# A change to a kernel

A Trainium2 kernel in Tile for eight cores. Each change is traced through the code before it is run; then its result is given, and at the end why.

## The inputs

From the reference program:

~~~python
D_MODEL = 2048
BATCH = 1
SEQ = 1024
DEPTH = 1
D_MIX = D_MODEL
D_BRANCH = D_MIX // 4
RWKV_HEAD = 64
RWKV_HEADS = D_BRANCH // RWKV_HEAD
RWKV_LORA_W = 64
RWKV_LORA_A = 64
RWKV_GN_EPS = 64e-5
ATT_HEAD = 64
ATT_Q_HEADS = D_BRANCH // ATT_HEAD
ATT_KV_HEADS = 2
ATT_GROUP = ATT_Q_HEADS // ATT_KV_HEADS
WINDOW = 128
ATT_BLOCK = WINDOW
NEG_INF = -1e30
POOL_WINDOWS = (2, 4, 8, 16)
POOL_GROUPS = len(POOL_WINDOWS)
POOL_CH = D_BRANCH // POOL_GROUPS
SGU_CHUNK = 128
SGU_GROUPS = 4
SGU_CH = D_BRANCH // SGU_GROUPS
LN_EPS = 1e-5
NORM_EPS = 1e-6
A_COLS = 3 * D_BRANCH + RWKV_LORA_W + RWKV_LORA_A
B_COLS = D_BRANCH + 2 * ATT_KV_HEADS * ATT_HEAD
C_COLS = D_BRANCH
D_COLS = 2 * D_BRANCH
G_COLS = D_MIX
D_IN = A_COLS + B_COLS + C_COLS + D_COLS + G_COLS
SPLITS = (A_COLS, A_COLS + B_COLS, A_COLS + B_COLS + C_COLS, A_COLS + B_COLS + C_COLS + D_COLS)
kernel_name = 'hybrid_parallel_rwkv7_swa_pool_sgu'
_first_inputs = setup_float32
~~~

The reference program's inputs, by name, type and shape, before any split over the cores:

~~~text
x: bfloat16 [1, 1024, 2048]
pre_norm_w: bfloat16 [1, 2048]
post_norm_w: bfloat16 [1, 2048]
w_in: bfloat16 [1, 2048, 6016]
shift_mu: bfloat16 [1, 1664]
rwkv_w0: bfloat16 [1, 512]
rwkv_w_up: bfloat16 [1, 64, 512]
rwkv_a0: bfloat16 [1, 512]
rwkv_a_up: bfloat16 [1, 64, 512]
rwkv_k_k: bfloat16 [1, 512]
rwkv_k_a: bfloat16 [1, 512]
rwkv_r_k: bfloat16 [1, 8, 64]
rwkv_ln_w: bfloat16 [1, 512]
rwkv_ln_b: bfloat16 [1, 512]
attn_sinks: bfloat16 [1, 8]
pool_w: bfloat16 [1, 4, 128, 128]
pool_scale: bfloat16 [1, 512]
sgu_norm_w: bfloat16 [1, 512]
sgu_w: bfloat16 [1, 4, 128, 128]
sgu_b: bfloat16 [1, 4, 128]
w_out: bfloat16 [1, 2048, 2048]
~~~

## The kernel

This version passes the check below. Parts that the changes do not touch are left out, as marked.

~~~python
import numpy as np
import ml_dtypes
import concourse.bass as bass
from concourse import mybir
BF = mybir.dt.bfloat16
F32 = mybir.dt.float32
I32 = mybir.dt.int32
OP = mybir.AluOpType
AF = mybir.ActivationFunctionType
AX = mybir.AxisListType
MUL, ADD, SUB, MAX = OP.mult, OP.add, OP.subtract, OP.max
GROUPS = [list(range(8))]
H = slice(64, 128)
LO = slice(0, 64)
T = 1024
ORDERED = {mybir.EngineType.PE, mybir.EngineType.Pool, mybir.EngineType.SP, mybir.EngineType.DVE, mybir.EngineType.Activation}
CW = float(np.exp(-0.5))
class Clock:
# ... lines 19 to 27 left out
    def where(ap):
        es = mybir.dt.size(ap.dtype) if hasattr(mybir.dt, "size") else (4 if ap.dtype in (F32, I32) else 2)
        dims = list(ap.ap)
        try:
            st, n = int(dims[0][0]), int(dims[0][1])
# ... lines 33 to 76 left out
    def run(self, gens):
        live = [[g, None] for g in gens]
        while live:
            now = self.t["T"]
            best, when = None, 1e7
            for th in live:
                r = th[1]() if th[1] else 0.0
                if r <= now + 0.02:
                    best, when = th, now
                    break
                if r < when:
                    best, when = th, r
            assert best is not None, "no stage can go on"
            self.t["T"] = max(now, when)
            try:
                best[1] = next(best[0])
            except StopIteration:
                live.remove(best)
# ... lines 95 to 144 left out
def kernel(tc, ins, outs):
    nc = tc.nc
    clk = Clock()
    V, S, P, PE = Eng(nc.vector, "V", clk), Eng(nc.scalar, "A", clk), Eng(nc.gpsimd, "P", clk), Eng(nc.tensor, "T", clk)
# ... lines 149 to 158 left out
    with tc.manual_schedule(engines=ORDERED), pool_ctx as pool, wk_ctx as wk, mm_ctx as pmm, pk_ctx as pwk, \
# ... lines 160 to 162 left out
        def wt(shape, dt, tag):
            return wk.tile(shape, dt, name=tag, tag=tag)
# ... lines 165 to 167 left out
        banks = [pmm.tile([128, 512], F32, name=f"mm{i}") for i in range(4)]
        def on(*aps):
            return lambda: max(clk.ready(a) for a in aps)
        def eng(keys, *aps, slack=0.8):
            return lambda: max([clk.t[k] - slack for k in keys] + [clk.ready(a) for a in aps])
        def flag(*names):
            return lambda: max(flags.get(n, 1e8) for n in names)
        def both(*cs):
            return lambda: max(c() for c in cs)
        def mark(name, dt=0.0):
            flags[name] = max(clk.t.values()) + dt if dt else 0.0
# ... lines 179 to 183 left out
        def give(i):
            free[i] = clk.touch.get(banks[i][:].tensor.name, 0.0) + clk.LAT
# ... lines 186 to 190 left out
        arena = tl([128, 16384], BF, "arena")
# ... lines 192 to 197 left out
        ident = cns[:, 0:128]
        prew_b = tl([128, 16], BF, "prew_b")
        magic = tl([128, 4], F32, "magic")
# ... lines 201 to 209 left out
        wc = arena[:, 14336:16384].rearrange("p (a n) -> p a n", a=16)
# ... lines 211 to 215 left out
        def hold(dst, src):
            V.tensor_copy(out=dst, in_=src)
# ... lines 218 to 252 left out
        sk_b = tl([128, 1], BF, "sk_b")
# ... lines 254 to 257 left out
        sink = tl([128, 1], F32, "sink")
        nsink = tl([128, 1], F32, "nsink")
# ... lines 260 to 270 left out
        def rsqrt(dst, v, n, tag):
            a = wt([128, n], F32, "rsq_a" + tag)
            V.tensor_scalar(out=a[:].bitcast(I32), in0=v.bitcast(I32), scalar1=1, scalar2=None,
                            op0=OP.arith_shift_right)
            V.tensor_tensor(out=dst.bitcast(I32), in0=magic[:, 0:n], in1=a[:].bitcast(I32), op=SUB)
            for _ in range(2):
                yield eng("V", dst)
                V.tensor_tensor(out=a[:], in0=dst, in1=dst, op=MUL)
                V.scalar_tensor_tensor(out=a[:], in0=a[:], scalar=-0.5, in1=v, op0=MUL, op1=MUL)
                V.scalar_tensor_tensor(out=dst, in0=a[:], scalar=1.5, in1=dst, op0=ADD, op1=MUL)
        def rsqrt1(dst, v):
            a = wt([128, 2], F32, "rsq_1")
            V.tensor_scalar(out=a[:, 0:1].bitcast(I32), in0=v.bitcast(I32), scalar1=1, scalar2=None, op0=OP.arith_shift_right)
            V.tensor_tensor(out=dst.bitcast(I32), in0=magic[:, 0:1], in1=a[:, 0:1].bitcast(I32), op=SUB)
            V.tensor_scalar(out=a[:, 1:2], in0=v, scalar1=-0.5, scalar2=None, op0=MUL)
            for _ in range(2):
                V.tensor_scalar(out=a[:, 0:1], in0=dst, scalar1=a[:, 1:2], scalar2=dst, op0=MUL, op1=MUL)
                V.tensor_scalar(out=dst, in0=a[:, 0:1], scalar1=1.5, scalar2=dst, op0=ADD, op1=MUL)
        hq = tl([128, 8, 4, 4, 128], BF, "hq")
        hT = [arena[:, 12288 + 512 * i:12800 + 512 * i].rearrange("p (a n) -> p a n", a=4) for i in range(4)]
# ... lines 291 to 298 left out
        P.memset(loT[:, 0:2], 0.0)
        P.memset(kAll[H], 0.0)
        ssq = tl([128, 2], F32, "ssq")
        junk = arena[:, 4096:5120]
        act(out=junk[:], in_=x_own[:, 0:1024], func=AF.Square, accum_out=ssq[:, 0:1])
        junk2 = arena[:, 5120:6144]
        V.scalar_tensor_tensor(out=junk2[:], in0=x_own[:, 1024:2048], scalar=1.0, in1=x_own[:, 1024:2048],
                               op0=MUL, op1=MUL, accum_out=ssq[:, 1:2])
        ms = tl([128, 1], F32, "ms")
        V.tensor_scalar(out=ms[:], in0=ssq[:, 0:1], scalar1=ssq[:, 1:2], scalar2=2048e-6, op0=ADD, op1=ADD)
        rx = tl([128, 1], F32, "rx")
        rsqrt1(rx[:], ms[:])
        xs = arena[:, 2048:4096]
# ... lines 312 to 314 left out
        V.tensor_scalar(out=prew[:], in0=prew_b[:], scalar1=float(np.sqrt(2048.0)), scalar2=None, op0=MUL)
        for i in range(4):
            pt = ps((128, 4, 128), BF)
            for a in range(4):
                PE.transpose(out=pt[:, a, :], in_=xs[:, (4 * i + a) * 128:(4 * i + a + 1) * 128], identity=ident)
            if i % 2 == 0:
                V.tensor_tensor(out=hT[i][:], in0=pt[:],
                                in1=prew[:, 4 * i:4 * i + 4].unsqueeze(2).to_broadcast([128, 4, 128]), op=MUL)
            else:
                for a in range(4):
                    act(out=hT[i][:, a, :], in_=pt[:, a, :], func=AF.Copy, scale=prew[:, 4 * i + a:4 * i + a + 1])
        junk_ps = ps()
        for _ in range(9):
            PE.matmul(junk_ps[:], lhsT=ident, rhs=xs[:, 0:512], start=True, stop=True)
        shared = [hq[:], loT[:], kAll[:], vAll[:]] + [t[:] for t in st_rx + ba_rx + cd_rx + os_rx]
        with tc.collective(replica_groups=GROUPS, shared_outs=shared, sems=18) as cc:
# ... lines 331 to 334 left out
            for i in range(4):
                inc = bcast(hq[:, :, i], hT[i][:], sem[i], repeat="R p a f -> S p R a f")
                cc.wait_inc(sem[i], inc, acquire=[hq[:, :, i]])
            hold(wlo[0:1, 0, 0:1], hT[2][0:1, 0, 0:1])
            SY.dma_start(out=wlo[:], in_=w_in[:, :, 1536:1664])
            param_math()
            def lora():
# ... lines 342 to 345 left out
                S.copy(out=lo_s[:], in_=plo[:])
                loV = loT[:, 2:2 + T].rearrange("p (r f) -> p r f", r=8)
                i1 = bcast(loV, lo_s[:], sem[4], repeat="R p f -> S p R f")
                cc.wait_inc(sem[4], i1, acquire=[loV])
                hold(wkv[0:1, 0, 0:1], lo_s[0:1, 0:1])
            AR = tl([128, 2, 4, 2, 128], BF, "AR")
            P.memset(AR[LO, 0], 0.0)
            P.memset(AR[H, 1], 0.0)
            rmask = tl([128, 512], F32, "rmask")
            P.memset(rmask[:], 1.0)
            P.memset(rmask[:].rearrange("p (c t) -> p c t", c=4)[:, :, 0:1], 0.0)
            mz = tl([128, 3, 514], BF, "mz")
            P.memset(mz[H, :, 0:2], 0.0)
            qz = [tl([128, 512], BF, f"qz{p}") for p in range(2)]
            P.memset(qz[0][H], 0.0)
            P.memset(qz[1][H], 0.0)
            TM = tl([128, 8 * 192 + 64], BF, "TM")
            P.memset(TM[:, 1536:1600], 0.0)
            MT = tl([128, 8 * 64 + 64], BF, "MT")
            P.memset(MT[:], 0.0)
            S_all = tl([128, 8, 64], BF, "S_all")
            P.memset(S_all[:], 0.0)
            QS = tl([128, 1024], BF, "QS")
            P.memset(QS[H], 0.0)
            vn = tl([128, 64 + 4 * 64], BF, "vn")
            P.memset(vn[:, 0:64], 0.0)
            ones_b = tl([64, 512], BF, "ones_b")
            P.memset(ones_b[:], 1.0)
            cs = tl([64, 16 + T], F32, "cs")
            P.memset(cs[:, 0:16], 0.0)
# ... lines 376 to 380 left out
            par_rows = {0: H, 1: LO}
            z1 = tl([128, 3, 512], BF, "z1")
            def evac_z(i, p, src, eng):
                rows = src[1]
                for dst, sc in ((z1[par_rows[p], i, :], hp[rows, 4 + i:5 + i]), (mz[par_rows[p], i, 1:513], par[rows, i:i + 1])):
                    if eng is S:
                        act(out=dst, in_=src[0], func=AF.Copy, scale=sc)
                    else:
                        V.tensor_scalar(out=dst, in0=src[0], scalar1=sc, scalar2=None, op0=MUL)
            a_rk, a_qv = banks[0:2], banks[2:4]
            def first(ws, q):
                for a_, w_, p_ in ws:
                    for k in range(4 * q, 4 * q + 4):
                        mmk(a_, w_, k, p_)
            f_rk = [(a_rk[p], wg["rk"], p) for p in range(2)]
            f_qv = [(a_qv[p], wg["qv"], p) for p in range(2)]
            def own_kv():
# ... lines 398 to 401 left out
                k_s = kvs[LO, 0:1024].rearrange("p (a n) -> p a n", a=8)
                for g in range(2):
                    S.copy(out=k_s[:, 4 * g:4 * g + 4, :], in_=pk_[64 * g:64 * g + 64, :].unsqueeze(1).to_broadcast([64, 4, 128]))
# ... lines 405 to 408 left out
                V.tensor_copy(out=v_s[:].rearrange("p (g s) f -> p g s f", g=2),
                              in_=pv_[:].rearrange("p (g f) -> p g f", g=2).unsqueeze(2).to_broadcast([128, 2, 4, 64]))
                kV = kAll[LO]
                vV = vAll[:].rearrange("p (r f) -> p r f", r=8)
                i2 = bcast(kV, k_s[:], sem[5], rearrange="R p S f -> S p R f")
                cc.wait_inc(sem[5], i2, acquire=[kV])
                i3 = bcast(vV, v_s[:], sem[6], rearrange="R p S f -> S p R f")
# ... lines 416 to 423 left out
            wload(wg["cd"][:, :, 0:64], 3968 + 1024, 64)
            wload(wg["cd"][:, :, 64:128], 3968 + 1536, 64)
            wcsel = bass.ds((pid // 2) * 128 + 2432, 128)
            SY.dma_start(out=wc[:], in_=w_in[:, :, wcsel])
# ... lines 428 to 431 left out
            wload(wg["cu"][:, :, 64:128], 2944, 64)
            SY.dma_start(out=sk_b[:], in_=ins["attn_sinks"][0, bass.ds(pid, 1)].partition_broadcast(128))
# ... lines 434 to 442 left out
            SY.dma_start(out=sgb[H], in_=ins["sgu_b"][0, 0].partition_broadcast(64))
# ... lines 444 to 446 left out
            def composite():
                V.scalar_tensor_tensor(out=plw[:], in0=plw[:], scalar=0.5, in1=psb[:], op0=MUL, op1=MUL)
                wcT = wt([128, 16, 128], BF, "big4")
                for i in range(2):
                    bk = yield from take()
                    pt = bfv(bk).rearrange("p (a n) -> p a n", a=8)
# ... lines 453 to 459 stand in the diff
                    give(bk)
                for i in range(2):
                    bk = yield from take()
                    yield on(wcT[:, 8 * i:8 * i + 8, :])
                    pt = banks[bk][:].rearrange("p (a n) -> p a n", a=8)
                    for a in range(8):
                        PE.matmul(pt[:, a, :], lhsT=wcT[:, 8 * i + a, :], rhs=plw[:], start=True, stop=True)
                    yield eng("A", pt)
                    S.copy(out=wg["cu"][:, 8 * i:8 * i + 8, 0:64], in_=pt[:])
                    give(bk)
            def out_params():
                V.tensor_copy(out=rk2[LO, 1:2], in_=rk2[H, 0:1])
                V.tensor_scalar(out=par[:, 8:10], in0=par_c[:], scalar1=0.5, scalar2=None, op0=MUL)
                V.tensor_scalar(out=lnw_b[:], in0=lnw_b[:], scalar1=0.5, scalar2=None, op0=MUL)
            def sgu_setup():
                V.tensor_scalar(out=sgb[H], in0=sgb[H], scalar1=0.5, scalar2=None, op0=MUL)
                swT = tl([128, 128], BF, "swT")
                bk = yield from take()
                pt = bfv(bk)[:, 0:128]
                PE.transpose(out=pt, in_=swr[:], identity=ident)
                yield eng("V", pt)
                V.tensor_tensor(out=swT[:], in0=pt, in1=cns[:, 8 * 128:9 * 128], op=MUL)
                give(bk)
                return swT
            def lora_shift():
                tlo = arena[:, 0:1024]
                d1 = arena[:, 1024:2048]
                V.tensor_scalar(out=tlo[:], in0=loT[:, 2:2 + T], scalar1=hp[:, 7:8], scalar2=None, op0=MUL)
                V.tensor_scalar(out=d1[:], in0=loT[:, 1:1 + T], scalar1=par[:, 3:4], scalar2=None, op0=MUL)
                V.tensor_tensor(out=tlo[:], in0=tlo[:], in1=d1[:], op=ADD)
                act(out=tlo[LO], in_=tlo[LO], func=AF.Tanh)
# ... lines 491 to 494 left out
            sg = {}
            def gate(name, p):
                bk = yield from take()
                a = banks[bk]
# ... lines 499 to 505 stand in the diff
                s = tl([128, 512], BF, f"sg{name}{p}")
                V.scalar_tensor_tensor(out=s[:], in0=th[:], scalar=1.0, in1=a[:], op0=ADD, op1=MUL)
                give(bk)
                sg[name, p] = s
                mark(("sg", name, p))
# ... lines 511 to 514 left out
            def rwkv_pre(tlo):
# ... lines 516 to 518 left out
                tw = arena[:, 5632:6656].bitcast(F32)
                act(out=tw[:], in_=px[:], func=AF.Tanh, scale=0.5, bias=hp[:, 0:1])
# ... lines 521 to 524 left out
                act(out=ta[:], in_=px[:], func=AF.Tanh, scale=0.5, bias=hp[:, 1:2])
                V.tensor_scalar(out=tw[:], in0=tw[:], scalar1=-0.5 * CW, scalar2=-0.5 * CW, op0=MUL, op1=ADD)
                L = arena[:, 3584:4608].bitcast(F32)
                V.tensor_tensor_scan(out=L[:], data0=rmask[:], data1=tw[:], initial=0.0, op0=MUL, op1=ADD)
                Lc = arena[:, 4608:5632].bitcast(F32)
                V.tensor_tensor(out=c4(Lc[:]), in0=c4(L[:]), in1=c4(L[:])[:, :, 63:64].to_broadcast([128, 4, 128]), op=SUB)
                V.tensor_tensor(out=tw[:], in0=Lc[:], in1=tw[:], op=SUB)
                return ta, tw, L, Lc
            def rwkv_exp(ta, tw, L, Lc):
                E, Ei, Em = [arena[:, 2048 + 512 * n:2560 + 512 * n] for n in range(3)]
                act(out=Em[:], in_=tw[:], func=AF.Exp)
                act(out=Ei[:], in_=Lc[:], func=AF.Exp, scale=-1.0)
                act(out=E[:], in_=Lc[:], func=AF.Exp)
                D1 = wt([64, 8], F32, "D1")
                F = wt([64, 8], F32, "F")
                for p in range(2):
                    act(out=D1[:, 4 * p:4 * p + 4], in_=c4(L[par_rows[p]])[:, :, 63], func=AF.Exp)
                    act(out=F[:, 4 * p:4 * p + 4], in_=c4(Lc[par_rows[p]])[:, :, 127], func=AF.Exp)
                return ta, E, Ei, Em, F, D1
            zrows = ((0, a_rk, LO), (1, a_rk, H), (2, a_qv, H))
            def rwkv_z(w_):
                i, a_, rows = zrows[w_]
                for p in range(2):
                    evac_z(i, p, (a_[p][rows], rows), V if i == 1 else S)
            def rwkv_zadd(i):
                V.tensor_copy(out=mz[LO, i, 0:1], in_=mz[H, i, 512:513])
                V.tensor_tensor(out=z1[:, i, :], in0=z1[:, i, :], in1=mz[:, i, 0:512], op=ADD)
            def ev_q():
                for p in range(2):
                    S.copy(out=qz[p][LO], in_=a_qv[p][LO])
            def rwkv(pre):
                ta, E, Ei, Em, F, D1 = pre
                rr, kk = z1[:, 0, :], z1[:, 1, :]
                k0 = arena[:, 6656:7168]
                V.tensor_scalar(out=k0[:], in0=kk, scalar1=par[:, 6:7], scalar2=None, op0=MUL)
                SQ = wt([128, 512], BF, "SQ")
                act(out=SQ[:], in_=kk, func=AF.Square, scale=par[:, 6:7])
                ga = arena[:, 7168:7680]
                V.tensor_scalar(out=ga[:], in0=ta[:], scalar1=0.5, scalar2=0.5, op0=MUL, op1=ADD)
                kf = arena[:, 7680:8192]
                V.tensor_scalar(out=kf[:], in0=ta[:], scalar1=hp[:, 2:3], scalar2=hp[:, 3:4], op0=MUL, op1=ADD)
# ... lines 566 to 575 left out
                P.tensor_tensor(out=RK[:], in0=rr, in1=kf[:], op=MUL)
# ... lines 577 to 584 left out
                V.tensor_scalar(out=rss[:], in0=pss[:, 0].rearrange("q p c -> q (p c)"), scalar1=1e-24, scalar2=None, op0=MAX)
# ... lines 586 to 591 left out
                V.tensor_tensor(out=F[:, 0:7], in0=F[:, 0:7], in1=D1[:, 1:8], op=MUL)
                NT = wt([128, 8, 128], BF, "NT")
                AM = wt([128, 8, 384], BF, "AM")
                rk.update(Bt=Bt, Kt=Kt, AM=AM, bon=bon)
                for c in range(8):
                    pa = ps()
                    cc_ = slice(128 * (c % 4), 128 * (c % 4) + 128)
                    ar = AR[:, c // 4, c % 4].rearrange("p a t -> p (a t)")
                    PE.matmul(pa[:, 0:256], lhsT=Bt[:, cc_], rhs=ar, start=True, stop=True)
                    PE.matmul(pa[:, 256:512], lhsT=Kt[:, cc_], rhs=ar, start=True, stop=True)
# ... lines 602 to 607 stand in the diff
                def prep(l):
                    if l > 6:
                        return
                    if l:
                        Yf[l] = wk.tile([128, 8, 128], BF, name="Yf", tag="Yf", bufs=3)
                        P.memset(Yf[l][:].rearrange("p c t -> p (c t)").rearrange("p (n h b) -> p n h b", h=2, b=1 << l)[:, :, 1, :], 0.0)
                    NL[l] = wk.tile([128, 8, 128], BF, name="NL", tag="NL", bufs=3)
                    (V if l < 2 else P).tensor_tensor(out=NL[l][:], in0=NT[:], in1=mask(l), op=MUL)
                for l in range(2):
# ... lines 617 to 623 stand in the diff
                    py = ps((128, 4, 128))
                    for c in range(4):
                        PE.matmul(py[:, c, :], lhsT=NL[0][:, 4 * p + c, :], rhs=ident, start=True, stop=False)
                        PE.matmul(py[:, c, :], lhsT=ident, rhs=ident, start=False, stop=True)
                    if p:
                        V.tensor_copy(out=X[:, 4 * p:4 * p + 4, :], in_=py[:])
                    else:
                        S.copy(out=X[:, 4 * p:4 * p + 4, :], in_=py[:])
                prep(2)
                for l in range(1, 7):
# ... lines 634 to 643 left out
                    for p in range(2):
                        yield on(X[:, 4 * p:4 * p + 4, :], NL[l][:])
                        for c in range(4):
                            PE.matmul(pcols(py[p], 0, c), lhsT=NL[l][:, 4 * p + c, :], rhs=cols(X[:, 4 * p + c, :], 0), start=True, stop=True)
                        if p:
                            V.tensor_copy(out=cols4(Yf[l], p, 0), in_=half_bank(py[p], 0))
                        else:
                            S.copy(out=cols4(Yf[l], p, 0), in_=half_bank(py[p], 0))
                    prep(l + 2)
                    for p in range(2):
                        yield on(Yf[l][:, 4 * p:4 * p + 4, :], XT[:, 4 * p:4 * p + 4, :])
                        if l < 6:
                            for c in range(4):
                                g = 4 * p + c
                                PE.matmul(pcols(py[p], 256, c), lhsT=ident, rhs=cols(X[:, g, :], 0), start=True, stop=False)
                                PE.matmul(pcols(py[p], 256, c), lhsT=XT[:, g, :], rhs=cols(Yf[l][:, g, :], 0), start=False, stop=True)
                            if p:
                                V.tensor_copy(out=cols4(X, p, 0), in_=half_bank(py[p], 256))
                            else:
                                S.copy(out=cols4(X, p, 0), in_=half_bank(py[p], 256))
                        pxt = ps()
                        for c in range(4):
                            g = 4 * p + c
                            if p:
                                PE.matmul(pcols(pxt, 0, c), lhsT=ident, rhs=cols(XT[:, g, :], 1), start=True, stop=False)
                            PE.matmul(pcols(pxt, 0, c), lhsT=Yf[l][:, g, :], rhs=cols(XT[:, g, :], 1), start=not p, stop=True)
                        if p:
                            S.copy(out=cols4(XT, p, 1), in_=half_bank(pxt, 0))
# ... lines 672 to 678 stand in the diff
                    q = slice(4 * p, 4 * p + 4)
                    pw = ps((128, 4, 128))
                    yield on(XT[:, q, :], WR[:, q, :])
                    for c in range(4):
                        PE.matmul(pw[:, c, :], lhsT=XT[:, 4 * p + c, :], rhs=WR[:, 4 * p + c, :], start=True, stop=True)
                    V.tensor_tensor(out=W[:, q, :], in0=pw[:], in1=rss[:, q].unsqueeze(2).to_broadcast([128, 4, 128]), op=MUL)
                for p in range(2):
                    q = slice(4 * p, 4 * p + 4)
                    yield on(W[:, q, :])
                    pmg = ps((128, 4, 128))
                    for c in range(4):
                        g = 4 * p + c
                        o = g * 192
                        PE.matmul(pmg[:, c, 0:64], lhsT=W[:, g, :], rhs=tmx[:, g, 0:64], start=True, stop=True)
                        PE.matmul(pmg[:, c, 64:128], lhsT=TM[:, o:o + 128], rhs=W[:, g, 64:128], start=True, stop=False)
# ... lines 694 to 700 stand in the diff
                    V.tensor_tensor(out=c4(QS[LO, 512 * p:512 * p + 512]), in0=c4(pq[LO]), in1=AR[par_rows[p], p, :, 1, :], op=ADD)
                rk["W"] = W
# ... lines 703 to 716 stand in the diff
                TMv = TM[:, 0:1536].rearrange("q (p c n) -> q p c n", p=2, c=4)
                tmx = rk["tmx"] = TM[:, 0:1536].rearrange("q (c n) -> q c n", c=8)
                half = {0: slice(64, 128), 1: slice(0, 64)}
                b3 = yield from take()
                pt3 = bfv(b3)[:, 0:512].rearrange("p (c t) -> p c t", c=4)
                for c in range(4):
                    PE.transpose(out=pt3[:, c, :], in_=vv[:, 128 * c:128 * c + 128], identity=ident)
                yield eng("A", pt3)
                for p in range(2):
                    S.copy(out=TMv[:, p, :, 128:192], in_=pt3[:, :, half[p]])
                give(b3)
                b4 = yield from take()
                yield on(TMv[:, :, :, 128:192])
                pav = banks[b4][:].rearrange("p (c n) -> p c n", c=8)
                for c in range(8):
                    PE.matmul(pav[:, c, :], lhsT=AM[:, c, 128:256], rhs=tmx[:, c, 128:192], start=True, stop=True)
                yield eng("A", pav)
                S.copy(out=WR[:, :, 64:128], in_=pav[:])
                give(b4)
                b1 = yield from take()
                pt1 = bfv(b1).rearrange("p (i c t) -> p i c t", i=2, c=4)
                for i, t_ in enumerate((Bt, Kt)):
                    for c in range(4):
                        PE.transpose(out=pt1[:, i, c, :], in_=t_[:, 128 * c:128 * c + 128], identity=ident)
                    yield None
                for p in range(2):
                    yield eng("A", pt1)
                    for i in range(2):
                        S.copy(out=TMv[:, p, :, 64 * i:64 * i + 64], in_=pt1[:, i, :, half[p]])
                give(b1)
                b2 = yield from take()
                pt2 = bfv(b2).rearrange("p (c t) -> p c t", c=8)
                for c in range(8):
                    PE.transpose(out=pt2[:, c, :], in_=AR[:, c // 4, c % 4, 0, :], identity=ident)
                for p in range(2):
                    yield eng("A", pt2)
                    act(out=WR[:, 4 * p:4 * p + 4, 0:64], in_=pt2[:, 4 * p:4 * p + 4, half[p]], func=AF.Copy, scale=-1.0)
                give(b2)
                mark("tok")
                bonv = rk["bonv"] = wt([128, 8, 64], BF, "bonv")
                P.tensor_tensor(out=bonv[:], in0=tmx[:, :, 128:192], in1=bon[:].unsqueeze(2).to_broadcast([128, 8, 64]), op=MUL)
            def rwkv_out(p):
                yield flag("tok", ("S", p))
                W, AM, tmx, bonv = rk["W"], rk["AM"], rk["tmx"], rk["bonv"]
                yield on(S_all[:, 4 * p + 3, :])
                pyy = ps((128, 4, 64))
                for c in range(4):
                    g = 4 * p + c
                    PE.matmul(pyy[:, c, :], lhsT=AM[:, g, 0:128], rhs=W[:, g, 64:128], start=True, stop=False)
                    PE.matmul(pyy[:, c, :], lhsT=AM[:, g, 256:384], rhs=tmx[:, g, 128:192], start=False, stop=False)
                    PE.matmul(pyy[:, c, :], lhsT=QS[:, 128 * g:128 * g + 128], rhs=S_all[:, g, :], start=False, stop=True)
                yv = wt([128, 4, 64], F32, f"yv{p}")
                S.copy(out=yv[:], in_=pyy[:])
                ysq = wt([128, 4, 64], F32, f"ysq{p}")
                act(out=ysq[:], in_=pyy[:], func=AF.Square)
                st = wt([128, 3, 4], F32, f"gst{p}")
                yield eng("V", yv[:])
                V.tensor_reduce(out=st[:, 0, :], in_=yv[:], axis=AX.X, op=ADD)
                V.tensor_scalar(out=st[:, 0, :], in0=st[:, 0, :], scalar1=1.0 / 64, scalar2=None, op0=MUL)
                yield eng("V", ysq[:])
                V.tensor_reduce(out=st[:, 1, :], in_=ysq[:], axis=AX.X, op=ADD)
                V.tensor_tensor(out=st[:, 2, :], in0=st[:, 0, :], in1=st[:, 0, :], op=MUL)
                yield eng("V")
                V.scalar_tensor_tensor(out=st[:, 1, :], in0=st[:, 1, :], scalar=1.0 / 64, in1=st[:, 2, :], op0=MUL, op1=SUB)
                V.tensor_scalar(out=st[:, 1, :], in0=st[:, 1, :], scalar1=0.0, scalar2=64e-5, op0=MAX, op1=ADD)
                rs = wt([128, 4], F32, f"grs{p}")
                yield from rsqrt(rs[:], st[:, 1, :], 4, str(p))
                V.scalar_tensor_tensor(out=st[:, 0, :], in0=st[:, 0, :], scalar=-1.0, in1=rs[:], op0=MUL, op1=MUL)
                yield eng("A", st[:])
                ynt = wt([128, 4, 64], BF, f"ynt{p}")
                for c in range(4):
                    if c % 2:
                        V.tensor_scalar(out=ynt[:, c, :], in0=yv[:, c, :], scalar1=rs[:, c:c + 1], scalar2=st[:, 0, c:c + 1], op0=MUL, op1=ADD)
                    else:
                        act(out=ynt[:, c, :], in_=yv[:, c, :], func=AF.Identity, scale=rs[:, c:c + 1], bias=st[:, 0, c:c + 1])
                yield eng("V", ynt[:])
                V.tensor_tensor(out=ynt[:], in0=ynt[:], in1=lnw_b[:].unsqueeze(1).to_broadcast([128, 4, 64]), op=MUL)
                V.tensor_tensor(out=yab[p][:, :, 64:128], in0=ynt[:], in1=bonv[:, 4 * p:4 * p + 4, :], op=ADD)
                yield flag(("att", p), ("sg", "ba", p))
                yield on(yab[p][:])
                pyt = ps((128, 512), BF)[:]
                for c in range(4):
                    PE.transpose(out=pyt[:, 128 * c:128 * c + 128], in_=yab[p][:, c, :], identity=ident)
                V.scalar_tensor_tensor(out=ba_src[p][:, :, 0, :], in0=c4(pyt), scalar=par[:, 8:9], in1=c4(sg["ba", p][:]), op0=ADD, op1=MUL)
                dup(ba_src[p])
                a2a("ba", p, 11 + p)
                mark(("barx", p), 2.5)
                yield flag(("barx", p), ("po2", p))
# ... lines 805 to 811 stand in the diff
                    bk = yield from take()
                    bks.append(bk)
                    pp = banks[bk][:].rearrange("p (j n) -> p j n", j=2)
                    bb = btab[:, 0:2, :] if (p == 0 and i == 0) else btab[:, 1:3, :]
                    for j in range(2):
                        b = 4 * p + 2 * i + j
                        q = qz[p][:, 128 * (2 * i + j):128 * (2 * i + j) + 128]
                        PE.matmul(pp[:, j, :], lhsT=ident, rhs=bb[:, j, :], start=True, stop=False)
                        if b == 0:
                            PE.matmul(pp[:, j, 0:128], lhsT=q, rhs=kAll[:, 0, :], start=False, stop=False)
                            PE.matmul(pp[:, j, 128:256], lhsT=q, rhs=kAll[:, 0, :], start=False, stop=True)
                        else:
                            PE.matmul(pp[:, j, :].rearrange("p (a t) -> p a t", a=2), lhsT=q, rhs=kAll[:, b - 1:b + 1, :], start=False, stop=True)
# ... lines 825 to 830 stand in the diff
                for b in range(4):
                    yield eng("A", nm[:])
                    act(out=pe_[:, b, :], in_=banks[bks[b // 2]][:, 256 * (b % 2):256 * (b % 2) + 256], func=AF.Exp, scale=0.125, bias=nm[:, b:b + 1], accum_out=sm[:, b:b + 1])
                    if b % 2:
# ... lines 835 to 840 stand in the diff
                for b in range(4):
                    for j in range(2):
                        PE.transpose(out=ptp[:, 2 * b + j, :], in_=pe_[:, b, 128 * j:128 * j + 128], identity=ident)
                pT = wt([128, 8, 128], BF, "att_pT")
                for h in range(2):
                    yield eng("A", ptp)
                    S.copy(out=pT[:, 4 * h:4 * h + 4, :], in_=ptp[:, 4 * h:4 * h + 4, :])
                give(bk)
                yield eng("V", es[:])
                V.tensor_tensor(out=sm[:], in0=sm[:], in1=es[:], op=ADD)
                V.reciprocal(out=sm[:], in_=sm[:])
                V.tensor_scalar(out=sm[:], in0=sm[:], scalar1=0.5, scalar2=None, op0=MUL)
                bk = yield from take()
                po = banks[bk][:, 0:256].rearrange("p (b n) -> p b n", b=4)
                yield on(pT[:])
# ... lines 856 to 864 left out
                V.tensor_tensor(out=yab[p][:, :, 0:64], in0=po[:], in1=sm[:].unsqueeze(2).to_broadcast([128, 4, 64]), op=MUL)
                give(bk)
                mark(("att", p))
            def dv_proj():
                for g in range(8):
# ... lines 870 to 905 stand in the diff
                for k in range(16):
                    mmk(a, wg["cu"], k, p)
# ... lines 908 to 916 stand in the diff
                yield eng("V")
                d = wt([64, 512], F32, "pd")
                lag = cs[:, bass.ds((16 + 512 * p) - (2 << (pidV // 2)), 512)]
                V.tensor_tensor(out=d[:], in0=cs[:, cur], in1=lag, op=SUB)
                if p == 0:
                    V.tensor_tensor(out=d[:, 0:16], in0=d[:, 0:16], in1=ctab[LO, 1:17], op=MUL)
                yield eng("V")
                yc = mz[LO, p, 0:512]
                V.scalar_tensor_tensor(out=yc[:], in0=d[:], scalar=ctab[LO, 0:1], in1=a[LO], op0=MUL, op1=SUB)
                give(bk)
# ... lines 927 to 939 stand in the diff
                for p in range(2):
                    yield flag(("cdrx", p), ("att", 0), ("att", 1), ("sg", "ba", p))
                    yield from outp("cd", p, True, False)
                    mark(("po2", p))
            def stage_gate():
                for n_, p in (("cd", 0), ("cd", 1), ("ba", 0), ("ba", 1)):
                    yield from gate(n_, p)
            def stage_attn():
                yield from attn(0)
                yield from attn(1)
            def dfin(p, gv, gu, yc, swT):
                yield eng("V")
# ... lines 952 to 970 stand in the diff
                for b in range(4):
                    PE.matmul(pd[:, 128 * b:128 * b + 128], lhsT=vn[:, 64 * b:64 * b + 128], rhs=swT[:], start=True, stop=True)
                yield eng("V", pd[:])
                yd = wt([128, 512], BF, "jk")
                V.scalar_tensor_tensor(out=c4(yd[H]), in0=c4(pd[H]), scalar=par[H, 9:10],
                                       in1=sgb[H].unsqueeze(1).to_broadcast([64, 4, 128]), op0=MUL, op1=ADD)
                give(bk)
                V.tensor_tensor(out=cd_src[p][H, :, 0, :], in0=c4(yd[H]), in1=c4(gu[H]), op=MUL)
                dup(cd_src[p])
            def a2a(nm, p, s):
                src = (ba_src if nm == "ba" else cd_src)[p]
                dst = (ba_rx if nm == "ba" else cd_rx)[p]
                inc = bcast(dst[:], src[:].rearrange("p j d t -> p (j d) t"), sem[s], rearrange="R p S f -> S p R f")
                cc.wait_inc(sem[s], inc, acquire=[dst[:]])
            po2 = {}
            def outp(nm, p, first, last):
                rx_ = (ba_rx if nm == "ba" else cd_rx)[p]
                if first:
                    po2[p] = []
                    for h in range(2):
                        po2[p].append(banks[(yield from take())])
# ... lines 992 to 996 left out
            def fin(p):
                os_ = wt([128, 2], F32, "os")
                zp = wg["cd" if p else "qv"][:].rearrange("p a n -> p (a n)")[:, 1024:2048]
                yield on(po2[p][0][:], po2[p][1][:])
# ... lines 1001 to 1004 left out
                inc = bcast(os_rx[p][:], os_[:], sem[13 + p], repeat="R p f -> S p R f")
                cc.wait_inc(sem[13 + p], inc, acquire=[os_rx[p][:]])
                t = wt([128, 8, 2], F32, "ost")
                V.tensor_tensor(out=t[:], in0=os_rx[p][:], in1=ctab[:, 17:25].unsqueeze(2).to_broadcast([128, 8, 2]), op=MUL)
                v = wt([128, 1], F32, "osv")
                V.tensor_reduce(out=v[:], in_=t[:].rearrange("p r k -> p (r k)"), axis=AX.X, op=ADD)
                V.tensor_scalar(out=v[:], in0=v[:], scalar1=1.0 / 2048, scalar2=1e-6, op0=MUL, op1=ADD)
# ... lines 1012 to 1014 left out
                V.scalar_tensor_tensor(out=o[:], in0=zp[:], scalar=r[:], in1=xres[p][:], op0=MUL, op1=ADD)
                inc = bcast(o_rx[p][:], o[:], sem[15 + p], repeat="R p f -> S p R f")
# ... lines 1017 to 1019 left out
            wo = {}
            def wo_load(nm, lo, hi):
                wo[nm] = arena[:, (0 if nm == "ba" else 8192):(8192 if nm == "ba" else 16384)].rearrange("p (r n) -> p r n", r=8)
                for hs, base in ((LO, lo), (H, hi)):
                    SY.dma_start(out=wo[nm][hs], in_=ins["w_out"][0, base:base + 512, :].rearrange("(r p) n -> p r n", p=64))
# ... lines 1025 to 1031 stand in the diff
                for p in range(2):
                    t = wg["rk"][:].rearrange("p a n -> p (a n)")[:, 1024 * p:1024 * p + 1024]
                    SY.dma_start(out=t[:], in_=ins["x"][0, bass.ds((pid // 2) * 128 + 512 * p, 128),
                                                       bass.ds((pid % 2) * 1024, 1024)])
                    xres.append(t)
                wo_load("ba", 512, 0)
# ... lines 1038 to 1051 left out
            rw = rwkv(pre)
            next(rw)
            own_kv()
            dv_proj()
            gvb = wt([128, 8, 64], F32, "gvb")
# ... lines 1057 to 1060 stand in the diff
~~~

## The check

Each version is built for the chip and then run in the instruction-level simulator with its race detector on. The run must end, and the outputs must be finite and agree with the reference within bounds. A version can fail by a data race, a semaphore race, a deadlock, NaN or inf, wrong values, a read of memory that it has not written, or a refusal by the build. The simulator fills memory that was never written with NaN and refuses most reads of bytes that still belong to an earlier tile. Tile gives a tile its slot at its first write; tiles of one tag take their slots in the order in which the code first writes them, while other ready work may be reordered; a deadlock over slots is found when the kernel is built.

## Change 1, to the kernel above

~~~diff
--- before.py
+++ after.py
@@ -453,7 +453,7 @@
                     for a in range(8):
                         PE.transpose(out=pt[:, a, :], in_=wc[:, 8 * i + a, :], identity=ident)
                     if i:
-                        mark("wc")
+                        wo_load("cd", 1024, 1536)
                     for a in range(0, 8, 4):
                         yield eng("A", pt)
                         S.copy(out=wcT[:, 8 * i + a:8 * i + a + 4, :], in_=pt[:, a:a + 4, :])
@@ -499,7 +499,7 @@
                 for k in range(16):
                     mmk(a, wg[name], k, p)
                     yield None
-                yield both(flag("gelu"), eng("A", a[:]))
+                yield eng("A", a[:])
                 th = rmask[:].bitcast(BF)[:, 512 * p:512 * p + 512]
                 act(out=th[:], in_=a[:], func=AF.Tanh, scale=0.5)
                 yield eng("V", th)
@@ -602,6 +602,8 @@
                     act(out=NT[:, c, :], in_=pa[:, 0:128], func=AF.Copy, scale=rss[:, c:c + 1])
                     V.tensor_tensor(out=AM[:, c, :], in0=pa[:, 128:512], in1=cns[:, 1024:1408], op=MUL)
                     yield eng("V", slack=0.8)
+                    if c == 5:
+                        mark("scores")
                 def mask(l):
                     return cns[:, 128 * (l + 1):128 * (l + 2)].unsqueeze(1).to_broadcast([128, 8, 128])
                 Yf, NL = {}, {}
@@ -617,7 +619,7 @@
                     prep(l)
                 X = wt([128, 8, 128], BF, "X")
                 XT = wt([128, 8, 128], BF, "XT")
-                mark("scores")
+                mark("AM")
                 V.tensor_tensor(out=XT[:], in0=NL[0][:], in1=ident.unsqueeze(1).to_broadcast([128, 8, 128]), op=ADD)
                 yield on(NL[0][:])
                 for p in range(2):
@@ -672,7 +674,8 @@
                         else:
                             V.tensor_tensor(out=cols4(XT, p, 1), in0=half_bank(pxt, 0), in1=cols4(XT, p, 1), op=ADD)
                 W = wt([128, 8, 128], BF, "W")
-                GF = wt([64, 8, 64], F32, "GF")
+                GF = wt([128, 8, 64], BF, "GF")
+                P.memset(GF[H], 0.0)
                 yield flag("tok")
                 WR, tmx = rk["WR"], rk["tmx"]
                 for p in range(2):
@@ -694,7 +697,7 @@
                         PE.matmul(pmg[:, c, 64:128], lhsT=TM[:, o + 64:o + 192], rhs=tmx[:, g, 128:192], start=False, stop=True)
                     V.tensor_tensor(out=MT[LO, 256 * p:256 * p + 256].rearrange("p (c n) -> p c n", c=4), in0=pmg[LO, :, 0:64],
                                     in1=ident[LO, 0:64].unsqueeze(1).to_broadcast([64, 4, 64]), op=ADD)
-                    V.tensor_tensor(out=GF[:, q, :], in0=pmg[LO, :, 64:128], in1=F[:, q].unsqueeze(2).to_broadcast([64, 4, 64]), op=MUL)
+                    S.copy(out=GF[LO, q, :], in_=pmg[LO, :, 64:128])
                     pq = ps()
                     for c in range(4):
                         PE.matmul(pq[:, 128 * c:128 * c + 128], lhsT=W[:, 4 * p + c, :], rhs=AM[:, 4 * p + c, 0:128], start=True, stop=True)
@@ -703,14 +706,15 @@
                 for c in range(7):
                     yield on(S_all[:, c, :], MT[LO, 256 * (c // 4):256 * (c // 4) + 256])
                     pst = ps((128, 64))
-                    PE.matmul(pst[:], lhsT=MT[:, 64 * c:64 * c + 128], rhs=S_all[:, c, :], start=True, stop=True)
-                    V.scalar_tensor_tensor(out=S_all[LO, c + 1, :], in0=pst[LO], scalar=F[:, c:c + 1], in1=GF[:, c, :], op0=MUL, op1=ADD)
+                    PE.matmul(pst[:], lhsT=ident, rhs=GF[:, c, :], start=True, stop=False)
+                    PE.matmul(pst[:], lhsT=MT[:, 64 * c:64 * c + 128], rhs=S_all[:, c, :], start=False, stop=True)
+                    act(out=S_all[LO, c + 1, :], in_=pst[LO], func=AF.Copy, scale=F[:, c:c + 1])
                     if c == 2:
                         mark(("S", 0))
                 mark(("S", 1))
             rk = {}
             def tokmajor():
-                yield flag("scores", "z2")
+                yield flag("AM", "z2")
                 Bt, Kt, AM, bon = rk["Bt"], rk["Kt"], rk["AM"], rk["bon"]
                 vv = z1[:, 2, :]
                 WR = rk["WR"] = wt([128, 8, 128], BF, "WR")
@@ -805,7 +809,7 @@
                 yield from outp("ba", p, False, True)
                 yield from fin(p)
             def attn(p):
-                yield both(flag("gelu", "sink"), lambda: 5.8)
+                yield lambda: 5.8
                 m = wt([128, 4], F32, "att_m")
                 bks = []
                 for i in range(2):
@@ -825,6 +829,9 @@
                     yield eng("V", pp)
                     V.tensor_reduce(out=m[:, 2 * i:2 * i + 2], in_=pp[:], axis=AX.X, op=MAX)
                 nm = wt([128, 4], F32, "att_nm")
+                if p == 0:
+                    V.tensor_copy(out=sink[:], in_=sk_b[:])
+                    V.tensor_scalar(out=nsink[:], in0=sk_b[:], scalar1=-1.0, scalar2=None, op0=MUL)
                 V.tensor_scalar(out=nm[:], in0=m[:], scalar1=-0.125, scalar2=nsink[:], op0=MUL, op1=OP.min)
                 sm = wt([128, 4], F32, "att_sm")
                 pe_ = wt([128, 4, 256], BF, "att_p")
@@ -835,6 +842,7 @@
                         give(bks[b // 2])
                 es = wt([128, 4], F32, "att_es")
                 act(out=es[:], in_=nm[:], func=AF.Exp, bias=sink[:])
+                mark(("exp", p))
                 bk = yield from take()
                 ptp = bfv(bk).rearrange("p (b t) -> p b t", b=8)
                 yield on(pe_[:])
@@ -870,36 +878,42 @@
                     for k in range(16):
                         PE.matmul(banks[0][:, 64 * g:64 * g + 64], lhsT=hq[:, g, k // 4, k % 4, :], rhs=wdv[:, k, :], start=k == 0, stop=k == 15)
             def stage_ev():
+                yield flag("scores")
+                yield eng("A")
+                ev_q()
                 for i, p in ((2, 0), (2, 1)):
                     yield eng("A")
                     evac_z(i, p, (a_qv[p][H], H), S)
-                yield eng("A")
-                ev_q()
-                give(2)
-                give(3)
+                    give(2 + p)
                 yield eng("V")
                 rwkv_zadd(2)
                 mark("z2")
                 yield eng("A")
-                act(out=gvb[:], in_=banks[0][:].rearrange("p (g n) -> p g n", g=8), func=AF.Gelu)
+                S.copy(out=gvb[:], in_=banks[0][:].rearrange("p (g n) -> p g n", g=8))
                 give(0)
+            def stage_st():
+                yield flag(("exp", 0), ("exp", 1))
+                yield eng("A")
+                act(out=gvb[:], in_=gvb[:], func=AF.Gelu)
                 q = wdv[:].rearrange("p a n -> p (a n)").bitcast(F32).rearrange("p (g n) -> p g n", g=8)
                 P.tensor_tensor(out=q[:], in0=gvb[:], in1=gvb[:], op=MUL)
                 for p in range(2):
                     st = tl([128, 8], F32, f"dst{p}")
+                    yield eng("V", gvb[:])
+                    V.tensor_reduce(out=st[:, 0:4], in_=gvs[p], axis=AX.X, op=ADD)
                     yield eng("V", q)
-                    V.tensor_reduce(out=st[:, 0:4], in_=gvs[p], axis=AX.X, op=ADD)
-                    yield eng("V")
                     V.tensor_reduce(out=st[:, 4:8], in_=q[:, 4 * p:4 * p + 4], axis=AX.X, op=ADD)
                     inc = bcast(st_rx[p][:], st[:], sem[7 + p], repeat="R p f -> S p R f")
                     cc.wait_inc(sem[7 + p], inc, acquire=[st_rx[p][:]])
                     mark(("st", p), 3.0)
-                yield flag("wc")
-                hold(arena[0:1, 8192:8193], st[0:1, 0:1])
+                hold(arena[0:1, 0:1], st[0:1, 0:1])
                 late_loads()
-                V.tensor_copy(out=sink[:], in_=sk_b[:])
-                V.tensor_scalar(out=nsink[:], in0=sk_b[:], scalar1=-1.0, scalar2=None, op0=MUL)
-                mark("sink")
+            def stage_gu(res):
+                yield flag(("exp", 0), ("exp", 1), ("cu", 0), ("cu", 1))
+                for p in range(2):
+                    yield eng("A")
+                    act(out=res[p][0][H], in_=res[p][0][H], func=AF.Gelu)
+                mark("gu")
             def cu(p):
                 bk = yield from take()
                 a = banks[bk]
@@ -908,9 +922,7 @@
                     yield None
                 gu = wt([128, 512], BF, f"gu{p}")
                 yield eng("A", a[:])
-                act(out=gu[H], in_=a[H], func=AF.Gelu)
-                if p:
-                    mark("gelu")
+                S.copy(out=gu[H], in_=a[H])
                 cur = slice(16 + 512 * p, 16 + 512 * p + 512)
                 yield eng("V")
                 V.tensor_tensor_scan(out=cs[:, cur], data0=ones_b[:], data1=a[LO], initial=cs[:, 15 + 512 * p:16 + 512 * p], op0=MUL, op1=ADD)
@@ -927,13 +939,14 @@
                 return gu, yc
             def stage_cd():
                 yield from composite()
-                res = []
+                res = cures
                 for p in range(2):
                     res.append((yield from cu(p)))
+                    mark(("cu", p))
                 swT = yield from sgu_setup()
                 for p in range(2):
                     gu, yc = res[p]
-                    yield flag(("sg", "cd", p), ("st", p))
+                    yield flag(("sg", "cd", p), ("st", p), "gu")
                     yield from dfin(p, gvs[p], gu, yc, swT)
                     a2a("cd", p, 9 + p)
                     mark(("cdrx", p), 3.0)
@@ -952,19 +965,26 @@
                 V.tensor_tensor(out=cd_src[p][LO, :, 0, :], in0=c4(yc[:]), in1=c4(sg["cd", p][LO]), op=MUL)
                 V.tensor_tensor(out=gu[H], in0=gu[H], in1=sg["cd", p][H], op=MUL)
                 yield eng("V")
-                st = wt([128, 8], F32, "dsum")
+                st = wt([128, 8], F32, f"dsum{p}")
                 V.tensor_reduce(out=st[:], in_=st_rx[p][:].rearrange("p r k -> p k r"), axis=AX.X, op=ADD)
-                V.tensor_scalar(out=st[:], in0=st[:], scalar1=1.0 / 512, scalar2=None, op0=MUL)
-                mq = wt([128, 4], F32, "dmq")
-                V.tensor_tensor(out=mq[:], in0=st[:, 0:4], in1=st[:, 0:4], op=MUL)
-                V.tensor_tensor(out=mq[:], in0=st[:, 4:8], in1=mq[:], op=SUB)
-                V.tensor_scalar(out=mq[:], in0=mq[:], scalar1=0.0, scalar2=1e-5, op0=MAX, op1=ADD)
-                rs = wt([128, 4], F32, "drs")
-                yield eng("V")
-                yield from rsqrt(rs[:], mq[:], 4, "d")
-                yield eng("V")
+                P.tensor_scalar(out=st[:], in0=st[:], scalar1=1.0 / 512, scalar2=None, op0=MUL)
+                mq = wt([128, 4], F32, f"dmq{p}")
+                P.tensor_tensor(out=mq[:], in0=st[:, 0:4], in1=st[:, 0:4], op=MUL)
+                P.tensor_tensor(out=mq[:], in0=st[:, 4:8], in1=mq[:], op=SUB)
+                P.tensor_scalar(out=mq[:], in0=mq[:], scalar1=0.0, scalar2=1e-5, op0=MAX, op1=ADD)
+                rs = wt([128, 4], F32, f"drs{p}")
+                a_ = wt([128, 8], F32, f"rsq_d{p}")
+                yield on(mq[:])
+                V.tensor_scalar(out=a_[:, 0:4].bitcast(I32), in0=mq[:].bitcast(I32), scalar1=1, scalar2=None, op0=OP.arith_shift_right)
+                V.tensor_tensor(out=rs[:].bitcast(I32), in0=magic[:], in1=a_[:, 0:4].bitcast(I32), op=SUB)
+                P.tensor_scalar(out=a_[:, 4:8], in0=mq[:], scalar1=-0.5, scalar2=None, op0=MUL)
+                for _ in range(2):
+                    P.tensor_tensor(out=a_[:, 0:4], in0=rs[:], in1=rs[:], op=MUL)
+                    P.tensor_tensor(out=a_[:, 0:4], in0=a_[:, 0:4], in1=a_[:, 4:8], op=MUL)
+                    P.tensor_scalar(out=a_[:, 0:4], in0=a_[:, 0:4], scalar1=1.5, scalar2=None, op0=ADD)
+                    P.tensor_tensor(out=rs[:], in0=rs[:], in1=a_[:, 0:4], op=MUL)
                 for b in range(4):
-                    V.tensor_scalar(out=vn[:, 64 + 64 * b:128 + 64 * b], in0=gv[:, b, :], scalar1=st[:, b:b + 1], scalar2=rs[:, b:b + 1], op0=SUB, op1=MUL)
+                    P.tensor_scalar(out=vn[:, 64 + 64 * b:128 + 64 * b], in0=gv[:, b, :], scalar1=st[:, b:b + 1], scalar2=rs[:, b:b + 1], op0=SUB, op1=MUL)
                 bk = yield from take()
                 yield on(vn[:])
                 pd = banks[bk]
@@ -1025,7 +1045,6 @@
             postw, xres = None, None
             def late_loads():
                 nonlocal postw, xres
-                wo_load("cd", 1024, 1536)
                 postw = wg["qv"][:].rearrange("p a n -> p (a n)")[:, 0:1024]
                 SY.dma_start(out=postw[:], in_=ins["post_norm_w"][0].partition_broadcast(128))
                 xres = []
@@ -1057,4 +1076,5 @@
             gvs = [gvb[:, 4 * p:4 * p + 4, :] for p in range(2)]
             clk.reset(T=0.0, V=1.9, A=0.0, P=0.5)
             free.update({1: 0.0})
-            clk.run([rw, rwkv_out(0), rwkv_out(1), stage_ev(), tokmajor(), stage_cd(), stage_attn(), stage_gate()])
+            cures = []
+            clk.run([rw, rwkv_out(0), rwkv_out(1), stage_ev(), tokmajor(), stage_attn(), stage_st(), stage_gu(cures), stage_cd(), stage_gate()])
~~~

### Trace

1. Hunks, in order.
   - composite: `mark("wc")` becomes `wo_load("cd", 1024, 1536)`, a DMA into arena 8192:16384.
   - gate: the wait on flag "gelu" goes.
   - score loop: "scores" is marked at c == 5. The old mark place becomes "AM".
   - GF: [64,8,64] F32 becomes [128,8,64] BF, with a Pool memset of the upper half.
   - GF write: a scaled V multiply becomes a plain `S.copy`.
   - state loop: two matmuls into `pst`, then a ScalarE scale.
   - tokmajor: waits "AM".
   - attn: the flags go, leaving 5.8. `sink`/`nsink` are made here, and ("exp", p) is marked.
   - stage_ev is split into stage_ev and stage_st, and stage_gu is added. Gelu runs in place on `gvb` and `gu`.
   - cu, stage_cd: `gu` is a raw copy; "cu" marks and the "gu" wait are added.
   - dfin: statistics move to Pool, with tags per p.
   - late_loads: loses the cd load. The run list and `cures` change.

2. Early weight load. Does it overwrite `wc` while it is needed? `wc` is arena 14336:16384. For i = 0 the transposes read `wc` 0..7. For i = 1 they read 8..15, and the load is written after `for a in range(8)` ends. No later printed line reads `wc`; the remaining copies read PSUM `pt`. The DMA is later in program order than all sixteen transposes, so Tile records the write-after-read. `hT`, at 12288:14336, is last used in the printed code before the generators run. The locations of `wdv`, Bt, Kt and RK are left out, so an overlap in 8192:12288 cannot be tested. `wo_load` and `wo` are bound before `clk.run`, so the names exist.

3. late_loads. `hold(arena[0:1, 0:1], st[0:1, 0:1])` writes one element, which the ba DMA over arena 0:8192 then replaces. `st` is the p = 1 tile, with columns 0:8 filled by two reduces. The hold now sits in the region of the first load into arena that remains there. The call follows the mark of ("st", 1) without a yield, so `wo["ba"]`, `postw` and `xres` are bound before `outp("ba")` and `fin`, which need "po2" and hence "cdrx" and "st".

4. GF arithmetic. Old: S[c+1] = F[c]·(MT·S[c]) + F[c]·G[c]. New: PSUM gets ident·GF[c] with `start=True, stop=False`, then MT·S[c] with `start=False, stop=True`; ScalarE scales by F[c]. The same expression results. For c = 0 the MT slice is 0:128, for c = 3 it is 192:320, for c = 6 it is 384:512, all inside 576 columns. Rows 64:128 of `pst` are not read.
   Is the upper half of the moving operand written? `P.memset(GF[H], 0.0)` covers it, and `GF[LO, q, :]` for p = 0, 1 covers groups 0..7. Both precede the loop. `S_all` is zeroed whole earlier. The matmul operands are both BF and the output is F32 in one bank. The first matmul has start, which the Trainium skill's PSUM page requires for clearing the written-bits; no other group opens in that tile between the two. GF rounds to bf16 before the add, but W, MT and S_all are bf16 already, so the added error is of the same kind. F has 64 partitions, matching `pst[LO]`.

5. stage_ev. Does the reorder free a bank too soon? `ev_q()` reads `a_qv[p][LO]` for both p first; then `evac_z(2, p)` reads H and `give(2 + p)` follows. For p = 0 bank 2 goes, for p = 1 bank 3. All reads precede the give. Bank 0 is copied to `gvb` before `give(0)`.

6. attn without its flags. Who writes `qz[p][LO]` before `PE.matmul(pp[:, j, 0:128], lhsT=q, ...)`? Only `ev_q`, which now waits "scores" and eng("A"). attn(0) waits only for clock 5.8 and a bank. No flag joins them. If attn were issued first, the matmul would read `qz` rows that nothing wrote.
   The banks limit this: `free.update({1: 0.0})` leaves bank 1 alone until stage_ev gives 2, 3 and 0. composite takes a bank four times, then cu(0) wants one for 16 matmuls of up to 512 columns, about 3.5 us. With composite's PSUM copies in between, bank 1 probably stays in use until about 6 us.
   "scores" comes after six V operations of 384 columns from PSUM, each about 0.5 us by the VectorE page's formula, from V = 1.9 plus small operations: roughly 5.5, less slack 0.8. rw is first in the list and stage_ev stands before stage_attn, so where both are ready `ev_q` is issued first. The order is probable, though the Clock's costs are left out.

7. sink. `V.tensor_copy(out=sink[:], in_=sk_b[:])` and `nsink` are written for p == 0 before `scalar2=nsink[:]` and `bias=sink[:]`. attn(1) follows attn(0) in one generator, so both are written before every printed use. This closes.

8. Flag cycles. rw needs "tok"; tokmajor needs "AM" (marked by rw earlier) and "z2" (stage_ev, after "scores", also earlier in rw). stage_st needs both "exp" marks, from attn, which needs only banks. stage_gu needs "exp" and "cu". stage_cd marks "cu" before it asks for "gu" and "st". gate no longer holds a bank while waiting on a flag. attn may hold one bank while it waits for a second; cu and gate holders release theirs without needing attention. No cycle stands in the printed lines.

9. Is any removed flag still awaited? "wc", "gelu" and "sink" have their printed waiters removed. `on` and `eng` are timing hints only; Tile orders the accesses.

10. Gelu in place. `gvb` gets the raw copy in stage_ev, before "exp", since attn needs a second bank that stage_ev gives. That copy comes after gives 2 and 3, so could stage_st precede it? stage_ev stands ahead of attention in the list and needs only V and A readiness, while stage_st needs eight exponentials and their chain. The order is again by clock but with microseconds of margin. `gu[H]` is copied by cu before the ("cu", p) mark, and dfin waits "gu"; that one is closed by flags.

11. dfin on Pool. All operands are SBUF: `st`, `mq`, `rs`, `a_`, `gv`, `vn`. None is PSUM, so the GpSimd restriction holds. Newton step: a = r²; a·(−0.5v); +1.5; r·a, equal to the old one. `a_` columns 4:8 are written by Pool before use; columns 0:4 by V before `rs`. `magic[:]` is [128,4], matching. `vn` is reused for p = 1 after p = 0's matmuls, an ordinary tracked hazard. Growth is some tens of bytes, less GF's saving.

12. gate. `th` overwrites `rmask`, whose printed reader is the scan in `rwkv_pre`, which precedes `clk.run` because `rw = rwkv(pre)` takes its result. Closed.

13. Weighing. The arithmetic, operand legality and flags hold. The riskiest new access is the attention read of `qz`, likely kept behind `ev_q` by the clock (5.8 in `attn` against "scores") and the list order, not by a flag. Next is the earlier load over arena 8192:12288, whose other tenants are left out. Neither is shown to fail, so the forecast is a pass with moderate confidence.

Verdict before the run: it passes the check (chance of passing: 69 in 100).

### Result

The version passed the check.

## Why change 1 passed

A near version read memory that it had not written, or went out of bounds:

~~~text
concourse.bass_interp.WorkerFailure: Worker process crashed during simulation: 1 (exit code 1), 4 (exit code 1), 7 (exit code 1)
Worker 1 raised RuntimeError: Attempt to read data for sbuf tensor nsink_165 (id: 29) accessed memory that's uninitialized
(The other workers' errors are in this exception's `raised`, and on stderr.)
~~~

From that version to this one:

~~~diff
--- before.py
+++ after.py
@@ -830,4 +830,7 @@
                     V.tensor_reduce(out=m[:, 2 * i:2 * i + 2], in_=pp[:], axis=AX.X, op=MAX)
                 nm = wt([128, 4], F32, "att_nm")
+                if p == 0:
+                    V.tensor_copy(out=sink[:], in_=sk_b[:])
+                    V.tensor_scalar(out=nsink[:], in0=sk_b[:], scalar1=-1.0, scalar2=None, op0=MUL)
                 V.tensor_scalar(out=nm[:], in0=m[:], scalar1=-0.125, scalar2=nsink[:], op0=MUL, op1=OP.min)
                 sm = wt([128, 4], F32, "att_sm")
@@ -937,6 +940,4 @@
             def stage_cd():
                 yield from composite()
-                V.tensor_copy(out=sink[:], in_=sk_b[:])
-                V.tensor_scalar(out=nsink[:], in0=sk_b[:], scalar1=-1.0, scalar2=None, op0=MUL)
                 res = cures
                 for p in range(2):
~~~

The place most easily broken is the first use of `nsink` in `attn(0)`. The change drops the wait `flag("gelu", "sink")` and the mark "sink", so only code order can put the write first. It does: under `if p == 0:` both `sink` and `nsink` are made from `sk_b` directly above `scalar2=nsink[:]`, in one generator with no yield between. `stage_attn` runs `attn(1)` after `attn(0)`, so its reads are covered. The `sk_b` DMA is written before `clk.run`, and Tile makes the V reads wait for it.

The near version wrote the pair in `stage_cd` after `yield from composite()`, which yields many times. No flag tied `attn` to that, so `attn(0)` could issue its read first. The message, "nsink_165 ... uninitialized", fits: `nsink` is read before `sink`, which only the later `es` exponential uses. The rule: Tile orders a read behind a write only if the write is issued earlier. In the kernel before the change, flag "sink" gave that order.

The `qz` matmuls of `attn(0)` come before the `nsink` read and, through `m`, feed the instruction that makes it. The one worker error printed names `nsink` and not `qz`, so in that worker's run `ev_q` had likely been issued first.

On a chip. No chip run of this version is shown, and a pass in the simulator leaves that open.

The trace in hindsight. The forecast was right. Step 7 decided it: the writes stand before `scalar2=nsink[:]`, and `attn(1)` follows `attn(0)`.

Step 11 is false in "some tens of bytes". Per partition the four small tiles go from 32+16+16+16 = 80 bytes to 2 × (32+16+16+32) = 192, a growth of 112 before padding and with one slot per tag (the pool's `bufs` is not printed); GF saves 1024, so the conclusion stands.

Step 6 rested on a guess: `Clock` costs are left out, and no flag joins `ev_q` to `attn`. Step 10's order for `gvb` is likewise by clock, and step 2 left arena 8192:12288 open. The pass settles all three for this schedule. Step 13 ranked `qz` as the riskiest access; the near run failed instead at `nsink`, which is closed in this version, as step 7 found, but was open in the near one.

To carry over. When a change removes a flag between generators that a scheduler interleaves, find the first reader of each buffer that flag guarded and check that its writer is issued earlier, for instance in the same generator or behind another flag.
